# A change to a kernel

A Trainium2 kernel in Tile. Each change is traced through the code before it is run; then its result is given, and at the end why.

## The inputs

From the reference program:

~~~python
D_MODEL = 1024
BATCH = 1
SEQ = 1024
DEPTH = 2
CTX_LEN = 256
GRID_W = 64
D_MIX = D_MODEL
D_SSD = D_MIX // 2
SSD_HEAD_DIM = 64
SSD_HEADS = D_SSD // SSD_HEAD_DIM
SSD_GROUPS = 2
SSD_HPG = SSD_HEADS // SSD_GROUPS
SSD_STATE = 128
SSD_CONV = 3
SSD_CHUNK = 128
D_S5 = D_MIX - D_SSD
S5_CH = 16
S5_GROUPS = D_S5 // S5_CH
S5_STATE = 64
FFN_CONV = 3
D_FF = 2816
XBC_DIM = D_SSD + 2 * SSD_GROUPS * SSD_STATE
D_PROJ = D_SSD + XBC_DIM + 2 * SSD_HEADS + D_S5
NORM_EPS = 1e-6
kernel_name = 'hybrid_bidir_ssd_s5_flow_block'
~~~

The reference program's inputs, by name, type and shape:

~~~text
x: float32 [1, 1024, 1024]
c: float32 [1, 1024]
ctx: float32 [1, 256, 1024]
c_ctx: float32 [1024]
w_ada: float32 [2, 1024, 6144]
b_ada: float32 [2, 6144]
g_pre_mix: float32 [2, 1024]
g_post_mix: float32 [2, 1024]
g_pre_ffn: float32 [2, 1024]
g_post_ffn: float32 [2, 1024]
w_in: float32 [2, 1024, 2064]
ssd_conv_w: float32 [2, 3, 1024]
ssd_conv_b: float32 [2, 1024]
ssd_dt_bias: float32 [2, 2, 8]
ssd_a_log: float32 [2, 2, 8]
ssd_d: float32 [2, 8]
ssd_norm_g: float32 [2, 512]
s5_a_re: float32 [2, 2, 32, 64]
s5_a_im: float32 [2, 2, 32, 64]
s5_log_dt: float32 [2, 2, 32]
s5_b_re: float32 [2, 32, 64, 16]
s5_b_im: float32 [2, 32, 64, 16]
s5_c_re: float32 [2, 32, 16, 64]
s5_c_im: float32 [2, 32, 16, 64]
s5_d: float32 [2, 512]
s5_glu_w: float32 [2, 512, 512]
s5_glu_b: float32 [2, 512]
w_out: float32 [2, 1024, 1024]
ffn_w_up: float32 [2, 1024, 5632]
ffn_conv_w: float32 [2, 3, 5632]
ffn_conv_b: float32 [2, 5632]
ffn_w_down: float32 [2, 2816, 1024]
~~~

## The kernel

This version passes the check below. Parts that the changes do not touch are left out, as marked.

~~~python
import math
from contextlib import ExitStack
import concourse.bass as bass
import concourse.tile as tile
from concourse import mybir
from concourse._compat import with_exitstack
F32 = mybir.dt.float32
F32R = mybir.dt.float32r
I32 = mybir.dt.int32
AF = mybir.ActivationFunctionType
OP = mybir.AluOpType
AX = mybir.AxisListType
P = 128
D = 1024
KT = D // P
SEQ = 1024
CTX = 256
TOK = SEQ + CTX
DEPTH = 2
NCH = TOK // P
NG = 32
GP = 16
NS = 64
CH = 16
T8 = 8
GAP = 2
CA = TOK // 8 + GAP
EPS = 1e-6
MAGIC = 12582912.0
HB = 640
# ... lines 31 to 47 left out
class Kern:
# ... lines 49 to 52 left out
        self.bg, self.fg, self.late, self.flags, self.fgn, self.ytb = [], [], [], set(), 1, 2
    def pools(self):
        tc, ctx = self.tc, self.ctx
        self.const = ctx.enter_context(tc.tile_pool(name="const", bufs=1))
        self.par = ctx.enter_context(tc.tile_pool(name="par", bufs=2))
# ... lines 58 to 62 left out
        self.dram = ctx.enter_context(tc.tile_pool(name="dram", bufs=1, space=bass.MemoryType.DRAM))
    def pool(self, name, bufs=1, **kw):
        return self.tc.tile_pool(name=name, bufs=bufs, reuse_waits="tile", **kw)
    def tick(self, n=1):
        for _ in range(n):
            late, self.late = self.late, []
            for k, f in late:
                if k:
                    self.late.append((k - 1, f))
                else:
                    f()
            for _ in range(self.fgn):
                while self.fg and next(self.fg[0], StopIteration) is StopIteration:
                    self.fg.pop(0)
            while self.bg:
                it = self.bg.pop(0)
                if next(it, StopIteration) is not StopIteration:
                    self.bg.append(it)
                    break
    def defer(self, k, f):
        self.late.append((k, f))
# ... lines 84 to 87 left out
    def order(self, later, first):
        self.tc.add_manual_dep(later.ins, first.ins.name,
                               mybir.DependencyInfo(mybir.DependencyClass.NoSync, mybir.DependencyReason.DATA),
                               reason="order of a queue")
    def flag(self, name, it):
        self.flags.add(name)
        def run():
            yield from it
            self.flags.discard(name)
        return run()
    def psum(self, name="ps"):
        return self.pss.tile([P, 512], F32, name=name, tag="ps")
    def consts(self):
# ... lines 101 to 103 left out
        self.ident = c.tile([P, P], F32, name="ident")
        nc.vector.tensor_scalar(self.ident, jp, 0.0, None, op0=OP.is_equal)
# ... lines 106 to 112 left out
        self.eye16 = c.tile([P, CH], F32, name="eye16")
        nc.vector.tensor_reduce(self.eye16, self.ident.rearrange("p (b c) -> p c b", c=CH), axis=AX.X, op=OP.add)
        self.sel = c.tile([P, 32], F32, name="sel")
        nc.vector.tensor_reduce(self.sel, self.ident.rearrange("p (j r) -> p r j", r=32),
# ... lines 117 to 140 left out
    def sincos(self, s, c, x, shape):
# ... lines 142 to 153 left out
        for cc in (c2, c3, rest):
            v.scalar_tensor_tensor(r, k, -cc, r, op0=OP.mult, op1=OP.add)
# ... lines 156 to 178 left out
    def s5_tables(self, l, pool, pa):
        nc, I = self.nc, self.I
        v = nc.vector
        lam = self.par.tile([P, 2, 3, 32], F32, name="lam", bufs=1)
        pw = pool.tile([P, 2, 9, 32], F32, name="pw")
        cN = pool.tile([P, 2, GP, CH], F32, name="cN")
        bb = pool.tile([P, 2, 2, GP, CH], F32, name="bb")
        dcol = pool.tile([P, 4], F32, name="dcol")
        if True:
            if True:
# ... lines 189 to 194 left out
                for j, nm in enumerate(("s5_c_re", "s5_c_im")):
                    self.sp.dma_start(crow[:, j], dap(I[nm], l * NG * CH * NS, [[NS, P], [P * NS, 4], [1, NS]]))
# ... lines 197 to 201 left out
                for j in range(2):
                    v.tensor_tensor(rows[:, 2 + j].rearrange("p (a n) -> p a n", a=2),
                                    rows[:, j].rearrange("p (a n) -> p a n", a=2),
                                    step.unsqueeze(2).to_broadcast([32, 2, NS]), op=OP.mult)
                yield
                ps = self.psum()
                for j in range(4):
                    self.pe.transpose(ps[:, j * 32:(j + 1) * 32], rows[:, j], self.ident[:32, :32])
                nl = pa.tile([P, 4, 32], F32, name="nl")
                v.tensor_copy(nl.rearrange("p a b -> p (a b)"), ps[:, :P])
                for j in range(2):
                    ps = self.psum()
                    for b4 in range(4):
                        for h in range(2):
                            self.pe.matmul(ps[h * NS:(h + 1) * NS, b4 * P:(b4 + 1) * P], crow[:, j, b4], self.ident,
                                             start=True, stop=True, tile_position=(0, h * NS))
                    for h in range(2):
                        pp = slice(h * NS, (h + 1) * NS)
                        nc.scalar.copy(cN[pp, j], ps[pp].rearrange("p (g a c) -> p g a c", a=2, c=CH)[:, :, h])
                ps = self.psum()
                self.pe.transpose(ps[:, :4], drow, self.ident[:4, :4])
                v.tensor_copy(dcol, ps[:, :4])
                brow = pa.tile([P, 2, GP, CH], F32, name="brow", tag="big", bufs=2)
                for j, nm in enumerate(("s5_b_re", "s5_b_im")):
                    self.sp.dma_start(brow[:, j], dap(I[nm], l * NG * NS * CH, [[CH, P], [2 * NS * CH, GP], [1, CH]]))
# ... lines 227 to 236 left out
                t1 = pa.tile([P, 4, 32], F32, name="t1")
                for a, b0, n in ((1, 1, 1), (2, 1, 2), (4, 1, 4)):
                    o = slice(a + b0, a + b0 + n)
                    bs = slice(b0, b0 + n)
                    ar = pw[:, 0, a:a + 1].to_broadcast([P, n, 32])
                    ai = pw[:, 1, a:a + 1].to_broadcast([P, n, 32])
                    self.cmul(v, pw[:, 0, o], pw[:, 1, o], ar, ai, pw[:, 0, bs], pw[:, 1, bs], t1[:, :n])
# ... lines 244 to 251 left out
                self.cmul(v, fr[:, 0], fr[:, 1], nr[:, 0], pw[:, 1, 1], nl[:, 0], nr[:, 3], t1[:, 0])
                v.tensor_tensor(fr, fr, nr[:, 2:3].to_broadcast([P, 2, 32]), op=OP.mult)
                yield
                u1 = pa.tile([P, GP, CH], F32, name="u1")
                for d in range(2):
                    fb = lambda j: fr[:, j, d * GP:(d + 1) * GP].unsqueeze(2).to_broadcast([P, GP, CH])
                    self.cmul(v, bb[:, 0, d], bb[:, 1, d], fb(0), fb(1), brow[:, 0], brow[:, 1], u1)
                sq = pa.tile([P, 2, 32], F32, name="sq")
                l8 = pw[:, 0, 8], pw[:, 1, 8]
                self.cmul(v, sq[:, 0], sq[:, 1], *l8, *l8, t1[:, 0])
                for i, (re, im) in enumerate((l8, (sq[:, 0], sq[:, 1]))):
                    v.tensor_copy(lam[:, i, 0], re)
                    v.tensor_scalar(lam[:, i, 1], im, -1.0, None, op0=OP.mult)
                    v.tensor_copy(lam[:, i, 2], im)
        T = dict(lam=lam, wt=self.dram.tile([P, GP, 2, 2, P], F32, name=f"wt{l}"),
                 ct=self.dram.tile([P, NG, 3 * P], F32, name=f"ct{l}"))
        self.T[l] = T
        return pw, cN, bb, dcol
    def s5_powers(self, par, j, n, rev, dg, G):
        a = par[0][:, j, 0:n, dg:dg + G]
# ... lines 272 to 278 stand in the diff
        def put(w, gs, d):
            ps = self.psum()
# ... lines 281 to 357 stand in the diff
                              dap(kk, (7 - s) * CH, [[240, CH], [240 * CH, NG], [1, P]]))
    def s5_inputs(self, T, X, ut, pool):
        nc = self.nc
        nxt = None
        for i in range(9):
            cur, nxt = nxt, []
            if i < 8:
                U = pool.tile([P, 4, CA], F32, name="U4", bufs=2)
                self.sp.dma_start(U, ut[:, 4 * i:4 * i + 4])
                nxt.append(U)
                for g in (2 * i, 2 * i + 1):
                    W = pool.tile([P, 2, 2, P], F32, name="tabW", bufs=3)
                    self.sp.dma_start(W, T["wt"][:, g])
                    nxt.append(W)
            if i:
                for q in range(2):
                    g = 2 * i - 2 + q
                    for d in range(2):
                        ps = self.psum()
                        pv = ps[:, :2 * CA].rearrange("p (j c) -> p j c", j=2)
                        for j in range(2):
                            for h in range(2):
                                self.pe.matmul(pv[h * NS:(h + 1) * NS, j], cur[1 + q][:, d, j, h * NS:(h + 1) * NS],
                                               cur[0][:, 2 * q + h], start=True, stop=True, tile_position=(0, h * NS))
                        nc.scalar.copy(X[:, :, d * GP + g, 1 - d:1 - d + CA], pv)
                if i % 2 == 0:
                    for d in range(2):
                        self.s5_pairs(T, X, d, i // 2 - 1, False, pool)
            yield
    def s5_pairs(self, T, X, d, m, post, pool):
        v = self.nc.vector
        cs, n = CA + 1, CA // 2
        o = (d * GP + 4 * m) * cs
        a, b = ((0, 1), (2, 1))[d] if post else ((1, 2), (1, 0))[d]
        def col(c, swap=False):
            return bass.AP(tensor=X.tensor, offset=X.offset + o + c + (32 * cs if swap else 0),
                           ap=[list(X.ap[0]), [-32 * cs if swap else 32 * cs, 2], [cs, 4], [2, n]])
        lam = T["lam"][:, 0, :, d * GP + 4 * m:d * GP + 4 * m + 4].unsqueeze(3)
        lm = [lam[:, 0:1].to_broadcast([P, 2, 4, n]), lam[:, 1:3].to_broadcast([P, 2, 4, n])]
        t = pool.tile([P, 2, 4, n], F32, name="sp")
        for j in range(2):
            v.tensor_tensor(t, col(a, j == 1), lm[j], op=OP.mult)
            v.tensor_tensor(col(b), col(b), t, op=OP.add)
    def s5_scan(self, T, X, pool):
        v = self.nc.vector
        cs = CA + 1
        def col(cf, cb, swap=False):
            return bass.AP(tensor=X.tensor, offset=X.offset + cf + (32 * cs if swap else 0),
                           ap=[list(X.ap[0]), [-32 * cs if swap else 32 * cs, 2], [GP * cs + cb - cf, 2], [cs, GP]])
        lam = T["lam"][:, 1].rearrange("p r (d g) -> p r d g", d=2)
        lm = lam[:, 0:1].to_broadcast([P, 2, 2, GP]), lam[:, 1:3]
        nc_ = CTX // T8
        for s in range(CA // 2 - GAP // 2):
            if s == 0:
                continue
            if s < nc_ // 2:
                cf, cb = 2 * s + 2, nc_ - 2 - 2 * s
            else:
                cf = 2 * s + GAP + 2
                cb = CA - 2 - (2 * s - nc_)
            if s == nc_ // 2:
                v.tensor_copy(X[:, :, 0:GP, nc_ + GAP], X[:, :, 0:GP, nc_])
                v.tensor_copy(X[:, :, GP:, CA], X[:, :, GP:, 0])
# ... lines 421 to 427 stand in the diff
            yield
    def s5_save(self, X, xh, d):
        tail = self.sp.tail
        for h in range(2):
            for j in range(2):
                i = self.sp.dma_start(xh[:, h, j * NS:(j + 1) * NS, d].rearrange("g n c -> n g c"),
                                      X[h * NS:(h + 1) * NS, j, d * GP:(d + 1) * GP, d:d + CA])
                self.order(i, tail)
    def s5_out(self, T, ut, xh, yd, pool, c0=0):
        nc = self.nc
        n = CA - c0
        L = {}
        for q in range(GP + 2):
            if q < GP:
                C = self.unit(4 * P, name="tabC").rearrange("p (g d m) -> p g d m", g=2, d=2)
                self.sp.dma_start(C.rearrange("p g d m -> p g (d m)"), T["ct"][:, 2 * q:2 * q + 2, :2 * P])
                if q % 2 == 0:
                    K = self.unit(4 * P, name="tabK").rearrange("p (g m) -> p g m", g=4)
                    self.sp.dma_start(K, T["ct"][:, 2 * q:2 * q + 4, 2 * P:])
                    U = self.unit(4 * CA, name="U4").rearrange("p (g c) -> p g c", c=CA)
                    self.sp.dma_start(U, ut[:, 2 * q:2 * q + 4])
                H = self.unit(4 * CA, name="H").rearrange("p (h d c) -> p h d c", h=2, d=2)
# ... lines 450 to 456 left out
            if q % 4 == 0:
                Y = pool.tile([P, 8, CA], F32, name="Y8")
            r = 2 * (q % 2)
            ps = self.psum()
            pv = ps[:, :2 * CA].rearrange("p (j c) -> p j c", j=2)
# ... lines 462 to 466 left out
            nc.scalar.copy(Y[:, r:r + 2, c0:], pv[:, :, c0:])
            if q % 4 == 3:
                for t in range(T8):
                    self.sp.dma_start(dap(yd, ((q // 4) * P * T8 + t) * CA + c0,
                                          [[T8 * CA, CH], [CH * T8 * CA, 8], [1, n]]),
                                      Y[t * CH:(t + 1) * CH, :, c0:])
            yield
    def params(self, l, q):
        nc, I, par = self.nc, self.I, self.par
        v = nc.vector
        pr = self.prs[l] = {}
        rows = par.tile([P, P], F32, name="rows", tag="rows", bufs=1)
# ... lines 479 to 487 left out
        ps = self.psum()
        self.pe.transpose(ps[:, :r], rows[:r], self.ident[:r, :r])
        cols = par.tile([P, r], F32, name="cols")
# ... lines 491 to 494 left out
        fc = par.tile([P, 4 * nt], F32, name="fcols")
        for i in range(2):
            fr = par.tile([P, P], F32, name="frows", tag="rows", bufs=1)
# ... lines 498 to 504 left out
            ps = self.psum()
            self.pe.transpose(ps[:, :n], fr[:n], self.ident[:n, :n])
# ... lines 507 to 509 left out
        small = par.tile([P, 40], F32, name="small")
# ... lines 511 to 516 left out
        ea = par.tile([P, 16], F32, name="ea")
        self.vexp(ea, small[:, 16:32], (P, 16))
        pr["ea"] = ea
        pr["hglu_b"] = par.tile([P, 4], F32, name="hglu")
        v.tensor_scalar(pr["hglu_b"], pr["s5_glu_b"], 0.5, None, op0=OP.mult)
    def cond(self):
# ... lines 523 to 526 left out
        ps = self.psum()
        self.pe.transpose(ps[:, :16], rows, self.ident[:16, :16])
# ... lines 529 to 532 left out
    def ada(self, l, pr, blocks, tags, ahead, gap=0):
        nc, v = self.nc, self.nc.vector
        if "ada" not in pr:
            pr["ada"] = self.par.tile([P, 48, 2], F32, name="ada")
        w = self.I["w_ada"]
        nb = len(blocks)
        todo = [(i, k2) for i in range(nb) for k2 in range(4)]
        raws, ps = {}, None
        for n in range(len(todo) + ahead):
# ... lines 542 to 547 left out
            if n >= ahead:
                i, k2 = todo[n - ahead]
                raw = raws.pop(n - ahead)
                if ps is None:
                    ps = self.psum()
                for kk in range(2):
                    k = 2 * k2 + kk
                    j = k % 4
                    self.pe.matmul(ps[32 * j:32 * j + 32], self.cv[:, k, 30 - 2 * i:62 - 2 * i], raw[:, kk],
                                   start=i == 0 and k < 4, stop=i == nb - 1 and k >= 4, tile_position=(0, 32 * j))
            for _ in range(1 + gap):
                yield
        sb = self.wp.tile([P, 512], F32, name="adas", tag="adaw", bufs=1)
        nc.scalar.copy(sb, ps)
        yield
        ps = self.psum()
        m = 2 * nb
# ... lines 565 to 567 left out
        v.tensor_tensor(pr["ada"][:, c0:c0 + 4 * nb].rearrange("p (i j) r -> p i j r", j=4),
                        ps[:, :4 * m].rearrange("p (j i r) -> p i j r", j=4, r=2),
                        pr["b_ada"][:, c0:c0 + 4 * nb].rearrange("p (i j) -> p i j", j=4).unsqueeze(3)
                        .to_broadcast([P, nb, 4, 2]), op=OP.add)
    def modvec(self, pr, which):
        v, par = self.nc.vector, self.par
        a = pr["ada"]
        def g(nm):
            return pr[nm].unsqueeze(2).to_broadcast([P, 8, 2])
        if which in ("A1", "A2"):
            s0, gn = (8, "g_pre_mix") if which == "A1" else (32, "g_pre_ffn")
            t = par.tile([P, 8, 2], F32, name=which)
            v.tensor_scalar(t, a[:, s0:s0 + 8], 1.0, None, op0=OP.add)
            v.tensor_tensor(t, t, g(gn), op=OP.mult)
        else:
            s0, gn = (16, "g_post_mix") if which == "G1" else (40, "g_post_ffn")
            t = par.tile([P, 8, 2], F32, name=which)
            v.tensor_tensor(t, a[:, s0:s0 + 8], g(gn), op=OP.mult)
        pr[which] = t
    def split(self, src, nk, n=P, eng=None):
# ... lines 588 to 593 left out
        nc.scalar.copy(hi[:, :m], raw[:, :m])
# ... lines 595 to 607 left out
    def stats(self, xs, n, pool, bufs=3):
# ... lines 609 to 618 left out
        ps = self.psum()
# ... lines 620 to 625 left out
        for j0 in range(0, nt, 4):
            m = min(4, nt - j0)
            ps = self.psum()
            for j in range(m):
                self.pe.matmul(ps[:, j * P:(j + 1) * P], rs[:, j0 + j:j0 + j + 1].to_broadcast([P, P]), self.ident,
                                 start=True, stop=True)
            nc.scalar.copy(R[:, j0 * P:(j0 + m) * P], ps[:, :m * P])
# ... lines 633 to 636 left out
    def prenorm(self, xs, blk, R, A, B, out, pool, eng=None):
        nc, v = self.nc, self.nc.vector
        t0, n, _ = blk
# ... lines 640 to 646 left out
    def split_act(self, t, n, eng=None):
        hi, lo = self.unit(n, F32R, "ahi"), self.unit(n, F32R, "alo")
        self.nc.scalar.copy(hi, t)
        (eng or self.nc.vector).tensor_tensor(lo, t, hi.bitcast(F32), op=OP.subtract)
        return hi, lo
    def postnorm(self, xs, blk, G, pool, save):
        nc, v = self.nc, self.nc.vector
        t0, n, _ = blk
        R = yield from self.stats(xs, n, pool)
        for k in range(KT):
# ... lines 657 to 659 left out
            for sl, r in self.segs(t0, n):
                v.scalar_tensor_tensor(xs[k][:, sl], xs[k][:, sl], G[:, k, r:r + 1], xk[:, sl], op0=OP.mult, op1=OP.add)
# ... lines 662 to 664 left out
    def load_block(self, blk, pool):
        nc = self.nc
        t0, n, _ = blk
        xt = pool.tile([P, KT, HB], F32, name="xt", tag="big", bufs=2)
        for j in range(n // P):
# ... lines 670 to 674 left out
            for h in range(2):
                ps = self.psum()
                for k in range(4):
                    self.pe.transpose(ps[:, k * P:(k + 1) * P], t[:, (4 * h + k) * P:(4 * h + k + 1) * P], self.ident)
                nc.scalar.copy(xt[:, 4 * h:4 * h + 4, j * P:(j + 1) * P], ps.rearrange("p (k t) -> p k t", k=4))
        return [xt[:, k] for k in range(KT)]
    def save_block(self, xs, blk):
        t0, n, _ = blk
        for k in range(KT):
            self.sp.dma_start(self.xd[:, k, t0:t0 + n], xs[k])
    def store_out(self, xs, blk, pool):
        nc = self.nc
        t0, n, _ = blk
        for j in range(n // P):
            for h in range(2):
                ps = self.psum()
                for k in range(4):
                    self.pe.transpose(ps[:, k * P:(k + 1) * P], xs[4 * h + k][:, j * P:(j + 1) * P], self.ident)
                ob = pool.tile([P, 512], F32, name="ob", tag="nt")
                nc.scalar.copy(ob, ps)
# ... lines 695 to 698 left out
    def proj(self, w, H, parts):
        for b, o, n in parts:
# ... lines 701 to 703 left out
            self.tick()
    def proj_first(self, ws, a):
        o = [[(t0, n, self.psm.tile([P, 512], F32, name="mm")[:, :n]) for t0, n in BLK0[0][2]] for _ in ws]
        for k in range(KT):
            for (whi, wlo), pieces in zip(ws, o):
                for t0, n, ps in pieces:
                    self.mm3(ps, (whi[:, k:k + 1], wlo[:, k:k + 1]), a[k:k + 1], slice(t0, t0 + n), k == 0, k == KT - 1)
        def it(pieces):
            for t0, n, ps in pieces:
                yield 0, t0, n, ps
                self.tick()
        return [it(p) for p in o]
# ... lines 716 to 722 stand in the diff
            nc.scalar.copy(ub[:, :, c:c + n // T8], ps.rearrange("p (c t) -> p t c", t=T8))
        def put():
            for g in range(8):
                self.sp.dma_start(dap(ut, (8 * m + g) * CA, [[NG * CA, CH], [CH * NG * CA, T8], [1, CA]]),
                                  ub[g * CH:(g + 1) * CH])
        self.defer(0, put)
    def proj_dt(self, l, H, parts, dtT):
        nc, g = self.nc, self.nc.gpsimd
        raw = self.wp.tile([P, KT, 16], F32, name="rawdt", tag="raw")
        self.sp.dma_start(raw, self.win(l, 1536, 16))
# ... lines 733 to 736 left out
        for d in range(2):
            s = slice(32 * d, 32 * d + 8)
            nc.scalar.copy(dhi[:, :, s], raw[:, :, 8 * d:8 * d + 8])
            g.tensor_tensor(dlo[:, :, s], raw[:, :, 8 * d:8 * d + 8], dhi[:, :, s].bitcast(F32), op=OP.subtract)
        for _, t0, n, ps in self.proj((dhi, dlo), H, parts):
            h = t0 // HB
            nc.scalar.copy(dtT[64 * h:64 * h + 64, t0 - h * HB:t0 - h * HB + n], ps[:64])
    def proj_z(self, l, H, m, w, parts, xbc, pool, tanh=False):
        nc = self.nc
        for _, t0, n, ps in self.proj(w, H, parts):
# ... lines 747 to 754 left out
            self.defer(0, lambda t0=t0, n=n, zb=zb: self.sp.dma_start(xbc[m, :, t0:t0 + n], zb))
            yield
    def conv(self, raw, o, n, i, tok, xbc, pr, pool, pp):
# ... lines 758 to 760 left out
        for a in range(0, n, m):
# ... lines 762 to 765 left out
            for k in (1, 2):
                x = raw[:, b + k:b + k + c]
                if pp:
                    p = pp.tile([P, 384], F32, name="cvp")[:, :c]
# ... lines 770 to 774 left out
            self.defer(1, lambda t=t, a=a, c=c: self.sp.dma_start(xbc[4 + i, :, tok + a:tok + a + c], t))
    def proj_conv(self, l, H, i, parts, xbc, pr, halo, pool, pp, src=None):
# ... lines 777 to 779 left out
        for b in range(2):
# ... lines 781 to 792 left out
            for _, t0, n, ps in src or self.proj(w, H, part):
                p0 = t0 - HB + 2 if b else (1 if t0 < CTX else o + 1 + t0 - CTX)
                nc.scalar.copy(cv[:, p0:p0 + n], ps)
            if b:
                self.conv(cv, 0, HB + 1, i, HB - 1, xbc, pr, pool, pp)
            else:
                if ctx:
                    self.conv(cv, 0, CTX, i, 0, xbc, pr, pool, pp)
                n = HB - CTX
                self.conv(cv, o, n - 1, i, CTX, xbc, pr, pool, pp)
                g.tensor_copy(halo[:, i], cv[:, o + n - 1:o + n + 1])
    def ssd_pre(self, dtT, pr, cumr, keep, pool, S):
        nc, v = self.nc, self.nc.vector
        W = NCH * 16
        pvs = []
        for j0, m in ((0, 3), (3, 2)):
            ps = self.psum()
            for j in range(m):
                self.pe.transpose(ps[:, j * P:(j + 1) * P], dtT[:, (j0 + j) * P:(j0 + j + 1) * P], self.ident)
# ... lines 812 to 814 left out
        v3 = lambda t: t.rearrange("p (c k) -> p c k", k=16)
        x, e, s, t, q = mk("dt_x"), mk("dt_e"), mk("dt_s"), mk("dt_t"), mk("dt_q")
        for c0, m, pv in pvs:
            for d in range(2):
                v.tensor_tensor(v3(x)[:, c0:c0 + m, 8 * d:8 * d + 8], pv[:, :, 32 * d:32 * d + 8],
                                pr["dt_bias"][:, None, 8 * d:8 * d + 8].to_broadcast([P, m, 8]), op=OP.add)
        v.scalar_tensor_tensor(t, x, -1.0, x, op0=OP.mult, op1=OP.min)
        self.vexp(e, t, (P, W), pool)
        v.tensor_scalar(t, e, 2.0, None, op0=OP.add)
        v.reciprocal(s, t)
        v.tensor_tensor(s, s, e, op=OP.mult)
        v.tensor_tensor(q, s, s, op=OP.mult)
        v.tensor_scalar(t, q, 2.0 / 17, None, op0=OP.mult)
        for i in (15, 13, 11, 9, 7, 5, 3):
            v.scalar_tensor_tensor(t, t, 2.0 / i, q, op0=OP.add, op1=OP.mult)
        v.scalar_tensor_tensor(t, t, 2.0, s, op0=OP.add, op1=OP.mult)
# ... lines 831 to 837 stand in the diff
        for d in range(2):
            self.pe.matmul(v3(ps[:, :W])[:, :, 8 * d:8 * d + 8], self.tri[:, d], v3(dA)[:, :, 8 * d:8 * d + 8],
                             start=True, stop=True)
        cum = mk("cum")
        v.tensor_copy(cum, ps[:, :W])
        yield
        ps = self.psum()
        self.pe.matmul(ps[:, :W], self.ones, dA, start=True, stop=True)
        etot = keep.tile([P, W], F32, name="etot")
        te = keep.tile([P, W], F32, name="te")
# ... lines 848 to 855 left out
        ps = self.psum()
        self.pe.transpose(ps[:, :P], cum[:, :P], self.ident)
        self.pe.transpose(ps[:W - P, P:2 * P], cum[:, P:], self.ident)
# ... lines 859 to 861 left out
        g = lambda a: a.rearrange("p (c d h) -> p c d h", c=NCH, d=2)
# ... lines 863 to 866 left out
    def ssd_xe(self, xs, c, d, S, pool):
        xe = pool.tile([P, 8, 64], F32, name="xe", tag="yt", bufs=self.ytb)
        self.nc.gpsimd.tensor_tensor(xe, xs.rearrange("p (h e) -> p h e", h=8),
                                     S["te"][:, c, d].unsqueeze(2).to_broadcast([P, 8, 64]), op=OP.mult)
        return xe
    def ssd_sum(self, bt, xe):
        ps = self.psum()
# ... lines 874 to 877 left out
    def ssd_state(self, cs, S, xbc, dr, pool):
# ... lines 879 to 881 left out
        for t in range(len(cs) + 3):
# ... lines 883 to 887 left out
            if 0 <= t < len(cs):
                c, xb = cs[t], XB.pop(t)
                xt = XT[t] = pool.tile([P, 768], F32, name="xs", bufs=3)
                ps = self.psum()
                for i in range(4):
                    self.pe.transpose(ps[:, i * P:(i + 1) * P], xb[:, i], self.ident)
                nc.scalar.copy(xt[:, :512], ps)
                ps = self.psum()
                for i in range(2):
                    self.pe.transpose(ps[:, i * P:(i + 1) * P], xb[:, 4 + i], self.ident)
                nc.scalar.copy(xt[:, 512:], ps[:, :2 * P])
# ... lines 899 to 901 left out
            if 0 <= t < len(cs):
                c, xt = cs[t], XT.pop(t)
                self.sp.dma_start(dr["xt"][c], xt)
                if c != 2:
                    hb = self.ssd_chain(self.ssd_sum(xt[:, 512:], XE.pop(t)), hb, c, 1, S, pool, "hb")
                    self.defer(1, lambda c=c, hb=hb: self.sp.dma_start(dr["hb"][c], hb))
            yield
    def ssd_chain(self, cur, prev, c, d, S, pool, tag):
# ... lines 910 to 912 left out
        et = S["etot"][:, c, d].unsqueeze(2).to_broadcast([P, 8, 64])
        if prev is None:
            nc.scalar.copy(h, cur)
        elif d:
            t = pool.tile([P, 512], F32, name="hs", tag="yt", bufs=self.ytb)
            nc.scalar.copy(t, cur)
# ... lines 919 to 939 left out
    def ssd_first(self, C, hf, S, xbc, dr, pool):
# ... lines 941 to 943 left out
        if c < NCH - 1:
            hf = self.ssd_chain(self.ssd_sum(xt[:, 512:], self.ssd_xe(xt[:, :512], c, 0, S, pool)), hf, c, 0, S, pool, "hf")
        if "R" in C:
# ... lines 947 to 949 left out
            if c != 1:
                C["hb"] = pool.tile([P, 512], F32, name="hbl", bufs=2)
                self.sp.dma_start(C["hb"], dr["hb"][0 if c == NCH - 1 else c + 1])
            cb = self.psum()
            for g in range(2):
                self.pe.matmul(cb[:, g * P:(g + 1) * P], C["bc"][:, g], C["bc"][:, 2 + g], start=True, stop=True)
# ... lines 956 to 967 left out
        if "R" in C:
            M, E = C["R"]
            v.tensor_tensor(M, M, E, op=OP.add)
            for g in range(2):
                v.tensor_tensor(M[:, 4 * g:4 * g + 4], M[:, 4 * g:4 * g + 4],
                                cb[:, None, g * P:(g + 1) * P].to_broadcast([P, 4, P]), op=OP.mult)
        return hf
    def ssd_second(self, C, pr, yp, pool):
        nc, v = self.nc, self.nc.vector
        M, xs, bc = C["R"][0], C["xt"], C["bc"]
        yd = self.psum()
        for h in range(8):
            o = (h % 2) * 64
            self.pe.matmul(yd[o:o + 64, (h // 2) * P:(h // 2 + 1) * P], xs[:, h * 64:(h + 1) * 64], M[:, h],
                             start=True, stop=True, tile_position=(0, o))
        v4 = lambda a: a.rearrange("p (k t) -> p k t", k=4)
        Y = pool.tile([P, 4, P], F32, name="Y", tag="yt", bufs=self.ytb)
        nc.gpsimd.tensor_tensor(Y, C["xf"], pr["dcol"].unsqueeze(2).to_broadcast([P, 4, P]), op=OP.mult)
        v.tensor_tensor(Y, v4(yd), Y, op=OP.add)
        off = [(hp, ec) for hp, ec in zip((C["hf"], C["hb"]), C["ec"]) if hp is not None]
        for hp, ec in off:
            yo = self.psum()
# ... lines 990 to 994 left out
    def ssd_norm(self, yp, tok, xbc, Y, blks, pr, pool):
# ... lines 996 to 1000 left out
        R = yield from self.stats([yp[:, k] for k in range(4)], 2 * P, pool, 2)
        for b, (t0, n, _) in enumerate(blks):
# ... lines 1003 to 1009 left out
    def s5_gate(self, l, yd, t0, segs, pieces, Y, pr):
        nc, v = self.nc, self.nc.vector
        tot = sum(n for _, n in segs)
        G, GS = [], []
        for k in range(4):
            g = self.unit(tot, name="g5")
            for o, n in segs:
                c0 = (t0 + o) // T8 + (GAP if t0 + o >= CTX else 0)
                self.sp.dma_start(g[:, o:o + n].rearrange("p (t c) -> p t c", t=T8),
                                  yd[k * P:(k + 1) * P, :, c0:c0 + n // T8])
            G.append(g)
        yield
        for k in range(4):
            nc.scalar.activation(G[k], G[k], AF.Gelu_apprx_tanh)
            GS.append(self.split_act(G[k], tot))
        yield
        for m in range(4):
            w = self.split(dap(self.I["s5_glu_w"], l * 512 * 512 + m * P, [[512, P], [P * 512, 4], [1, P]]), 4, eng=nc.gpsimd)
            s = self.unit(tot, name="sg")
            for si, o, n in pieces:
# ... lines 1030 to 1032 left out
                v.scalar_tensor_tensor(s[:, o:o + n], s[:, o:o + n], 1.0, G[m][:, o:o + n], op0=OP.add, op1=OP.mult)
            for o, n in segs:
                nc.scalar.activation(Y[4 + m][:, o:o + n].rearrange("p (c t) -> p c t", t=T8),
                                     s[:, o:o + n].rearrange("p (t c) -> p c t", t=T8), AF.Copy, scale=0.5)
            yield
    def wout(self, l, blk, y, new, mt):
        nc = self.nc
        a = [self.split_act(y[k], blk[1]) for k in range(KT)]
        for m in range(KT):
# ... lines 1042 to 1044 left out
            for o, n in blk[2]:
                ps = self.psm.tile([P, 512], F32, name="mm")[:, :n]
                self.mm3(ps, w, a, slice(o, o + n))
                nc.scalar.copy(out[:, o:o + n], ps)
            yield
    def ffn(self, l, blk, h2, new, pr, pool, ng):
# ... lines 1051 to 1061 left out
        def up_tile(j):
            half = []
            for s in range(2):
# ... lines 1065 to 1080 left out
                self.tick()
# ... lines 1082 to 1084 left out
            nc.scalar.copy(g[:, 0], half[0])
            v.tensor_tensor(g[:, 1], half[0], g[:, 0].bitcast(F32), op=OP.subtract)
            return g[:, 0], g[:, 1]
        G, acc = {}, []
        for gi, grp in enumerate(groups):
            for j in grp:
                if j not in G:
                    G[j] = up_tile(j)
            if gi + 1 < ng:
                j = groups[gi + 1][0]
                G[j] = up_tile(j)
            for m in range(KT):
# ... lines 1097 to 1100 left out
                self.tick()
                for o, c in pieces:
                    ps = self.psm.tile([P, 512], F32, name="mm")[:, :c]
                    self.mm3(ps, w, [G[j] for j in grp], slice(o, o + c))
                    if gi == 0:
                        nc.scalar.copy(acc[m][:, o:o + c], ps)
# ... lines 1107 to 1109 left out
    def mods(self, l, cbs, which, par=False, gap=0):
        if par:
            yield from self.params(l, self.sp)
        yield from self.ada(l, self.prs[l], cbs, ("adaw",), 1, gap)
        for w in which:
            self.modvec(self.prs[l], w)
    def chain(self, l, blk, mt, out, pool):
        pr = self.prs[l]
        yield from self.postnorm(mt, blk, pr["G1"], pool, True)
        R = yield from self.stats(mt, blk[1], pool)
        yield from self.prenorm(mt, blk, R, pr["A2"], pr["ada"][:, 24:32], out, pool)
    def s5_setup(self, l, side, engw, engc):
        pt = self.stack.enter_context(self.pool(f"tp{l}", side=side))
        with self.pool(f"s5a{l}", side=side) as pa:
            tp = yield from self.s5_tables(l, pt, pa)
        with self.pool(f"tab{l}", side=side) as pb:
            yield from self.s5_tabw(l, self.T[l], tp, pb, engw)
            for _ in range(4):
                yield
            yield from self.s5_tabc(l, self.T[l], tp, pb, engc)
    def open_keep(self, l):
        es = ExitStack()
        return es, es.enter_context(self.pool(f"keep{l}", side="right"))
    def layer(self, l, H):
        nc, dr = self.nc, self.dram
        pr = self.prs[l]
# ... lines 1136 to 1138 left out
        yd = dr.tile([512, T8, CA], F32, name=f"yd{l}")
        xh = dr.tile([GP, 2, P, 2, CA], F32, name=f"xh{l}")
        ut = dr.tile([P, NG, CA], F32, name=f"ut{l}")
        xbc = dr.tile([12, P, TOK], F32, name=f"xbc{l}")
        ds = dict(xt=dr.tile([NCH, P, 768], F32, name=f"xt{l}"), hb=dr.tile([NCH, P, 512], F32, name=f"hb{l}"),
                  cum=dr.tile([NCH * 16, P], F32, name=f"cum{l}"))
        p0, p1 = [[(b, o, n) for o, n in BLK0[b][2]] for b in range(2)]
        pz = [(0, CTX, HB - CTX)] + p1 if last else p0 + p1
        halo = self.par.tile([P, 8, 2], F32, name="halo")
        lefts, es = ExitStack(), ExitStack()
        rights, keep = self.open_keep(l) if l else self.keep0
        S = {}
        with self.inp0 if l == 0 else ExitStack() as es0:
            pool = self.pin if l == 0 else es0.enter_context(self.pool(f"in{l}", side="right"))
            conv = lambda i, p, pp=None, src=None: self.proj_conv(l, H, i, p, xbc, pr, halo, pool, pp, src)
            for i in range(4):
                conv(i, p0, None, self.first.pop(0) if l == 0 and i < 2 else None)
            if l:
                while self.fg:
                    self.tick()
                self.flush()
                self.before.close()
                self.fgn = 1
            T = self.T[l]
            dtT = self.unit(HB, name="dtT")
        with self.pool(f"u{l}") as pu:
# ... lines 1165 to 1178 stand in the diff
                conv(4, p0 + p1)
                conv(5, p0 + p1)
                while "in" in self.flags:
                    self.tick()
            nc.gpsimd.memset(X[:, :, 0:GP, 0], 0.0)
            def recur():
                yield from self.s5_scan(T, X, px)
                for d in range(2):
                    for m in range(4):
                        self.s5_pairs(T, X, d, m, True, post)
                        yield
            scan = recur()
            def go(n):
                for _ in range(n):
                    next(scan, None)
            post = lefts.enter_context(self.pool(f"sp{l}"))
            with self.pool(f"cp{l}") as pp, self.pool(f"pre{l}") as p2:
                sg = self.ssd_pre(dtT, pr, ds["cum"], keep, p2, S)
                next(sg)
                for i in (6, 7):
                    conv(i, pz, pp)
                    next(sg, None)
                    go(14)
                next(sg, None)
            with self.pool(f"cq{l}", 2) as pp:
# ... lines 1204 to 1215 stand in the diff
            ws = [wz(0), wz(1)]
            st = self.ssd_state([1, 0] + list(range(NCH - 1, 1, -1)), S, xbc, ds, p3)
            self.fg, self.fgn = [st], 2
            for _ in self.proj_z(l, H, 0, ws[0], pz, xbc, pool):
                pass
            for d in range(2):
                self.s5_save(X, xh, d)
            for _ in self.proj_z(l, H, 1, ws[1], pz, xbc, pool):
                pass
            while self.fg:
                self.tick()
            self.flush()
        lefts.close()
        pool = rights.enter_context(self.pool(f"ssda{l}", side="right"))
        first = 0 if not last else 2
        C = {c: self.ssd_loads(c, ds, xbc, c >= first, pool) for c in range(first + 2)}
        self.fgn = 1
        Y, mt = [], []
        def work():
            with self.pool(f"zb{l}") as p2:
                for m in (2, 3):
                    yield from self.proj_z(l, H, m, wz(m), pz, xbc, p2, True)
                self.flush()
            for _, n, _ in blks:
                Y.append([self.unit(n, name="Y") for _ in range(KT)])
            with self.pool(f"so{l}") as p2:
                yield from self.s5_out(T, ut, xh, yd, p2, CTX // T8 + GAP if last else 0)
            for b, (t0, n, ps) in enumerate(blks):
                sg = ps if b == 0 else [(0, n)]
                yield from self.s5_gate(l, yd, t0, sg, [(0, o, c) for o, c in ps], Y[b], pr)
        bg = work()
        def fill(it, n):
            for _ in range(n):
                next(it, None)
        pl = pool
        pool = rights.enter_context(self.pool(f"ssd{l}", side="right"))
        self.ytb = 3
        hf, norms = None, []
        for t in range(NCH + 2):
            if t + 1 < NCH and t + 1 not in C:
                C[t + 1] = self.ssd_loads(t + 1, ds, xbc, t + 1 >= first, pl)
            if t < NCH:
# ... lines 1258 to 1261 left out
            if first <= c < NCH:
# ... lines 1263 to 1275 left out
        rights.close()
        pn = es.enter_context(self.pool(f"n{l}", 3))
        pm = es.enter_context(self.pool(f"m{l}", 8))
# ... lines 1279 to 1281 left out
        for _ in range(7):
# ... lines 1283 to 1286 left out
        self.before = es
        self.stack = fs = ExitStack()
        pg = fs.enter_context(self.pool(f"f{l}", 2))
        self.fgn = 2
        self.fg = [self.chain(l, blks[1], mt1, H2[1], pn)]
        if not last:
            self.bg += [self.flag("A1", self.mods(1, range(4), ("A1",), True)),
                        self.s5_setup(1, "right", (g, g), (g, g))]
        self.fcb = 4 if last else 3
        H = [[], []]
        def finish(b, acc):
            blk = blks[b]
            yield from self.postnorm(acc, blk, pr["G2"], pn, not last)
            if last:
                yield from self.store_out(acc, blk, pn)
            else:
                R = yield from self.stats(acc, blk[1], pn)
                yield from self.prenorm(acc, blk, R, self.prs[1]["A1"], self.prs[1]["ada"], H[b], pn)
        for b, blk in enumerate(blks):
            acc = self.ffn(l, blk, H2[b], new, pr, pg, 3 if last else 5)
            if not last:
                while "A1" in self.flags:
                    self.tick()
                if b == 0:
                    self.bg.append(self.mods(1, range(4, 12), ("G1", "A2", "G2")))
            self.fg.append(finish(b, acc))
        while self.bg or last and self.fg:
            self.tick()
        self.flush()
        fs.close()
        return H
    def run(self):
# ... lines 1319 to 1321 left out
        self.xd = self.dram.tile([P, KT, TOK], F32, name="xd")
        self.prs = [None] * 2
        self.T = [None] * 2
        H = [[], []]
        v, g = nc.vector, nc.gpsimd
        self.keep0 = self.open_keep(0)
        self.tabs = ExitStack()
        pt = self.tabs.enter_context(self.pool("tp0", side="right"))
        def run(it):
            try:
                while True:
# ... lines 1333 to 1339 stand in the diff
            self.cond()
            par = self.params(0, g)
            next(par)
            it = self.ada(0, self.prs[0], range(4), ("raw", "wlo", "adaw", "raw", "wlo"), 5)
            for _ in range(3):
                next(it)
            xt = self.load_block(BLK0[0], pool)
            for _ in range(5):
                next(it)
            next(par)
            st = self.stats(xt, HB, p2)
            next(st)
            for _ in range(3):
                next(it)
            next(st)
            for _ in range(3):
                next(it)
            R = run(st)
# ... lines 1358 to 1360 left out
            ws = [self.split(self.win(0, (4 + i) * P), KT, eng=g) for i in range(2)]
            run(self.prenorm(xt, BLK0[0], R, *a, H[0], p2, g))
            self.first = self.proj_first(ws, H[0])
            tb = self.s5_tables(0, pt, pa)
            next(tb)
            xt1 = self.load_block(BLK0[1], pool)
            st = self.stats(xt1, HB, p2)
            next(st)
            run(par)
            next(tb)
            R = run(st)
            tp = run(tb)
# ... lines 1373 to 1383 stand in the diff
            H = self.layer(l, H)
        self.before.close()
@with_exitstack
def tile_flow_block(ctx: ExitStack, tc: tile.TileContext, ins, out):
    Kern(ctx, tc, ins, out).run()
_INS = ["x", "c", "ctx", "c_ctx", "w_ada", "b_ada", "g_pre_mix", "g_post_mix", "g_pre_ffn", "g_post_ffn",
        "w_in", "ssd_conv_w", "ssd_conv_b", "ssd_dt_bias", "ssd_a_log", "ssd_d", "ssd_norm_g",
        "s5_a_re", "s5_a_im", "s5_log_dt", "s5_b_re", "s5_b_im", "s5_c_re", "s5_c_im", "s5_d",
        "s5_glu_w", "s5_glu_b", "w_out", "ffn_w_up", "ffn_conv_w", "ffn_conv_b", "ffn_w_down"]
_OUTS = [((1, SEQ, D), "float32")]
def kernel(**inputs):
# ... lines 1395 to 1397 left out
    from concourse import mybir as _mybir
    from concourse.bass_utils import run_bass_kernel_spmd as _run
# ... lines 1400 to 1413 left out
~~~

## The check

Each version is built for the chip and then run in the instruction-level simulator with its race detector on. The run must end, and the outputs must be finite and agree with the reference within bounds. A version can fail by a data race, a semaphore race, a deadlock, NaN or inf, wrong values, a read of memory that it has not written, or a refusal by the build. The simulator fills memory that was never written with NaN and refuses most reads of bytes that still belong to an earlier tile. Tile gives a tile its slot at its first write; tiles of one tag take their slots in the order in which the code first writes them, while other ready work may be reordered; a deadlock over slots is found when the kernel is built. The race detector takes semaphore waits and drains, with what follows from them, as order. Queue order serves between TensorE's matmuls and transposes, except in the row-tile case below; on another engine it does not order a compute instruction's write after an earlier compute instruction's read, whatever the distance. It also counts as data races, when nothing orders them, two engines on one PSUM bank and 32-partition quadrant, reads included; two matmuls from different row tiles of one tiling mode into one bank and quadrant; and two Pool instructions in which different Q7 cores both read or both write the same 16 partitions, the cores being counted from each operand's start partition. A wait on an engine's compute instruction covers its earlier compute instructions. Most reads of SBUF or PSUM bytes last written under another tensor's name are refused, padding included.

## Change 1, to the kernel above

~~~diff
--- before.py
+++ after.py
@@ -272,7 +272,7 @@
         if rev:
             a = a[:, ::-1]
         return a.rearrange("p k g -> p g k").unsqueeze(3).to_broadcast([P, G, n, CH])
-    def s5_tabw(self, l, T, par, pool, engs):
+    def s5_tabw(self, l, T, par, pool, engs, nb=2, lag=0):
         nc = self.nc
         pw, cN, bb, dcol = par
         G = 2
@@ -281,77 +281,84 @@
             for g in range(G):
                 for j in range(2):
                     self.pe.transpose(ps[:, (2 * g + j) * P:(2 * g + j + 1) * P],
-                                        w[j][:, g].rearrange("p k c -> p (k c)"), self.ident)
-            ws = pool.tile([P, G, 2 * P], F32, name="ws")
+                                      w[j][:, g].rearrange("p k c -> p (k c)"), self.ident)
+            ws = pool.tile([P, G, 2 * P], F32, name="ws", bufs=1 if nb == 2 else 3)
             nc.scalar.copy(ws.rearrange("p g n -> p (g n)"), ps)
             self.defer(1, lambda: self.sp.dma_start(T["wt"][:, gs, d].rearrange("p g j n -> p g (j n)"), ws))
         for e in range(GP // G):
             for d in range(2):
                 gs = slice(G * e, G * e + G)
                 dg = d * GP + G * e
-                w = [pool.tile([P, G, 9, CH], F32, name=f"w{j}", bufs=2)[:, :, :8] for j in range(2)]
+                w = [pool.tile([P, G, 9, CH], F32, name=f"w{j}", bufs=nb)[:, :, :8] for j in range(2)]
                 t = pool.tile([P, G, 9, CH], F32, name=f"t{d}")[:, :, :8]
                 bq = lambda j: bb[:, j, d, gs].unsqueeze(2).to_broadcast([P, G, 8, CH])
                 self.cmul(engs[d], w[0], w[1], self.s5_powers(par, 0, 8, d == 0, dg, G),
                           self.s5_powers(par, 1, 8, d == 0, dg, G), bq(0), bq(1), t)
-                self.defer(0, lambda w=w, gs=gs, d=d: put(w, gs, d))
+                self.defer(lag, lambda w=w, gs=gs, d=d: put(w, gs, d))
                 yield
-    def s5_tabc(self, l, T, par, pool, engs):
+    def s5_tabc(self, l, T, par, pool, engs, nb=2, lag=0):
         nc, v = self.nc, self.nc.vector
         pw, cN, bb, dcol = par
         ct = T["ct"]
         kk = self.dram.tile([NG, CH, 15 * CH], F32, name=f"kk{l}")
         G = 2
-        bds = pool.tile([P, 2, 2, 4, 2, CH], F32, name="bds", tag="ws")
-        nc.gpsimd.memset(bds, 0.0)
-        def put(cc, pk, d, g0, e):
+        bds = [pool.tile([P, 2, 2, 4, 2, CH], F32, name="bds", tag="ws", bufs=1 if nb == 2 else 3)
+               for _ in range(2 if lag else 1)]
+        for bd in bds:
+            nc.gpsimd.memset(bd, 0.0)
+        st = {}
+        def store(cc, d, g0):
             k1 = 0 if d else 1
             for j in range(2):
                 for h in range(2):
                     self.sp.dma_start(dap(ct, (j * NS * NG + 2 * g0 + h) * 3 * P + d * P,
                                           [[NG * 3 * P, NS], [2 * 3 * P, G], [1, P]]),
                                       cc[j][h * NS:(h + 1) * NS, :, k1:k1 + 8].rearrange("p g k c -> p g (k c)"))
+        def put(cc, bd, q, d, e):
+            if e == 0:
+                st["pk"] = self.psum()
+            pk = st["pk"]
             k0 = 1 if d else 0
             for g in range(G):
                 i = G * e + g
                 for j in range(2):
-                    self.pe.matmul(pk[32 * i:32 * i + 32, :P],
-                                     bds[:, d, j, i].rearrange("p a c -> p (a c)"),
-                                     cc[j][:, g, k0:k0 + 8].rearrange("p k c -> p (k c)"),
-                                     start=j == 0, stop=j == 1, tile_position=(0, 32 * i))
-        def fold(pk, kks, q, d):
+                    self.pe.matmul(pk[32 * i:32 * i + 32, :P], bd[:, d, j, i].rearrange("p a c -> p (a c)"),
+                                   cc[j][:, g, k0:k0 + 8].rearrange("p k c -> p (k c)"),
+                                   start=j == 0, stop=j == 1, tile_position=(0, 32 * i))
+            if e == 0:
+                return
             pkv = pk[:, :P].rearrange("p (k c) -> p k c", c=CH)
             if d == 0:
+                kks = st["kks"] = pool.tile([P, 15, CH], F32, name="kks")
                 v.tensor_copy(kks[:, 7:15], pkv)
                 v.scalar_tensor_tensor(kks[:, 7], self.eye16, dcol[:, q:q + 1], kks[:, 7], op0=OP.mult, op1=OP.add)
             else:
+                kks = st["kks"]
                 v.tensor_copy(kks[:, 0:7], pkv[:, 0:7])
                 v.tensor_tensor(kks[:, 7], pkv[:, 7], kks[:, 7], op=OP.add)
                 self.defer(1, lambda: self.sp.dma_start(dap(kk, q * P * 240, [[240, P], [1, 240]]),
                                                         kks.rearrange("p k c -> p (k c)")))
         for q in range(4):
-            kks = pool.tile([P, 15, CH], F32, name="kks")
+            bd = bds[q % len(bds)]
             for d in range(2):
                 eng = engs[d]
                 for h in range(2):
                     pp = slice(h * NS, (h + 1) * NS)
-                    nc.scalar.copy(bds[pp, d, :, :, h, :], bb[pp, :, d, 4 * q:4 * q + 4])
-                pk = self.psum()
+                    nc.scalar.copy(bd[pp, d, :, :, h, :], bb[pp, :, d, 4 * q:4 * q + 4])
                 for e in range(2):
                     g0 = 4 * q + G * e
                     gs = slice(g0, g0 + G)
                     dg = d * GP + g0
                     t = pool.tile([P, G, 9, CH], F32, name=f"t{d}")
-                    cc = [pool.tile([P, G, 9, CH], F32, name=f"w{j}", bufs=2) for j in range(2)]
+                    cc = [pool.tile([P, G, 9, CH], F32, name=f"w{j}", bufs=nb) for j in range(2)]
                     cq = lambda j: cN[:, j, gs].unsqueeze(2).to_broadcast([P, G, 9, CH])
                     self.cmul(eng, cc[0], cc[1], self.s5_powers(par, 0, 9, d == 1, dg, G),
                               self.s5_powers(par, 1, 9, d == 1, dg, G), cq(0), cq(1), t)
                     eng.tensor_scalar(cc[1], cc[1], -1.0, None, op0=OP.mult)
-                    self.defer(0, lambda cc=cc, pk=pk, d=d, g0=g0, e=e: put(cc, pk, d, g0, e))
-                    if e == 1:
-                        self.defer(0, lambda pk=pk, kks=kks, q=q, d=d: fold(pk, kks, q, d))
+                    self.defer(min(lag, 1), lambda cc=cc, d=d, g0=g0: store(cc, d, g0))
+                    self.defer(lag, lambda a=(cc, bd, q, d, e): put(*a))
                     yield
-        for _ in range(4):
+        for _ in range(4 + 4 * lag):
             yield
         for s in range(T8):
             self.sp.dma_start(ct[s * CH:(s + 1) * CH, :, 2 * P:],
@@ -421,7 +428,9 @@
             cur = col(cf, cb)
             t1 = pool.tile([P, 2, 2, GP], F32, name="sc1", bufs=2)
             t2 = pool.tile([P, 2, 2, GP], F32, name="sc2", bufs=2)
-            v.tensor_tensor(t1, col(cf - 2, cb + 2), lm[0], op=OP.mult)
+            i = v.tensor_tensor(t1, col(cf - 2, cb + 2), lm[0], op=OP.mult)
+            if s == 1:
+                self.order(i, self.after)
             v.tensor_tensor(t2, col(cf - 2, cb + 2, True), lm[1], op=OP.mult)
             v.tensor_tensor(cur, cur, t1, op=OP.add)
             v.tensor_tensor(cur, cur, t2, op=OP.add)
@@ -716,7 +725,7 @@
     def proj_u(self, l, H, m, parts, ut, pool):
         nc = self.nc
         w = self.split(self.win(l, 1552 + m * P), KT, eng=nc.gpsimd)
-        ub = pool.tile([P, T8, CA], F32, name="ub")
+        ub = pool.tile([P, T8, CA], F32, name="ub", bufs=2)
         nc.gpsimd.memset(ub[:, :, CTX // T8:CTX // T8 + GAP], 0.0)
         for _, t0, n, ps in self.proj(w, H, parts):
             c = t0 // T8 + (GAP if t0 >= CTX else 0)
@@ -831,7 +840,7 @@
         dt = mk("dt")
         v.scalar_tensor_tensor(dt, x, 0.0, t, op0=OP.max, op1=OP.add)
         dA = x
-        v.scalar_tensor_tensor(v3(dA), v3(dt), -1.0, pr["ea"][:, None, :].to_broadcast([P, NCH, 16]),
+        self.after = v.scalar_tensor_tensor(v3(dA), v3(dt), -1.0, pr["ea"][:, None, :].to_broadcast([P, NCH, 16]),
                                op0=OP.mult, op1=OP.mult)
         yield
         ps = self.psum()
@@ -1165,14 +1174,18 @@
             for m in range(4):
                 self.proj_u(l, H, m, p0 + p1, ut, pu)
             self.proj_dt(l, H, p0 + p1, dtT)
+            while "tabs" in self.flags:
+                self.tick()
             self.flush()
+        if l == 0:
+            self.tab.close()
+            self.tabs.close()
+        self.fgn = 1
         px = lefts.enter_context(self.pool(f"X{l}"))
         X = px.tile([P, 2, 32, CA + 1], F32, name="X")
         with self.pool(f"inb{l}", side="right") as pool:
             conv = lambda i, p, pp=None: self.proj_conv(l, H, i, p, xbc, pr, halo, pool, pp)
             with self.pool(f"si{l}") as pu:
-                while "tabw" in self.flags:
-                    self.tick()
                 it = self.s5_inputs(T, X, ut, pu)
                 next(it)
                 self.fg.insert(0, self.flag("in", it))
@@ -1204,12 +1217,8 @@
                 for i in range(4):
                     conv(i, p1, pp)
                     go(10)
-            while "tabs" in self.flags:
-                self.tick()
             self.flush()
             go(200)
-        if l == 0:
-            self.tabs.close()
         wz = lambda m: self.split(self.win(l, m * P), KT, eng=g)
         with self.pool(f"za{l}", side="right") as pool, self.pool(f"st{l}") as p3:
             self.ytb = 3
@@ -1333,7 +1342,6 @@
                     next(it)
             except StopIteration as e:
                 return e.value
-        ptab = self.tabs.enter_context(self.pool("tab0", side="right"))
         self.inp0 = ExitStack()
         self.pin = self.inp0.enter_context(self.pool("in0", side="right"))
         with self.pool("r0", side="right") as pool, self.pool("nr0", 3, side="right") as p2, self.pool("s5a0") as pa:
@@ -1373,11 +1381,14 @@
             run(self.prenorm(xt1, BLK0[1], R, *a, H[1], p2))
             self.save_block(xt, BLK0[0])
             self.save_block(xt1, BLK0[1])
+        self.tab = ExitStack()
+        ptab = self.tab.enter_context(self.pool("tab0"))
         def tabs():
-            self.fgn = 2
-            yield from self.flag("tabw", self.s5_tabw(0, self.T[0], tp, ptab, (g, v)))
-            self.fgn = 1
-            yield from self.s5_tabc(0, self.T[0], tp, ptab, (g, v))
+            a = 0, self.T[0], tp, ptab, (g, v), 6, 2
+            yield from self.s5_tabw(*a)
+            yield from self.s5_tabc(*a)
+        self.fgn = 2
+        self.fg = [self.flag("tabs", tabs())]
         self.fg = [self.flag("tabs", tabs())]
         self.bg = [self.mods(0, range(4, 12), ("G1", "A2", "G2"), False, 1)]
         for l in range(DEPTH):
~~~

### Trace

1. Hunks in order.
- `s5_tabw` gains `nb=2, lag=0`. Tag `ws` gets 1 or 3 slots, `w0`/`w1` get `nb`, and the put is deferred by `lag`.
- `s5_tabc` gets the same parameters. `bds` becomes a list of one or two tiles under tag `ws`; `store` is split from `put`; `fold` merges into `put`; `pk` and `kks` live in `st`; the closing yields become `4 + 4 * lag`.
- `s5_scan` adds a NoSync edge at `s == 1` from `self.after`, which `ssd_pre` now sets.
- `ub` gets two slots.
- `layer` waits for "tabs" inside `u{l}`, then closes `tab` and `tabs`; the old waits and close go.
- `run` opens `tab0` on the left, later, with `nb=6, lag=2`, `fgn=2`, and assigns `fg` twice.

2. Does the doubled `self.fg = [self.flag("tabs", tabs())]` run the tables twice or strand the flag? The first generator is never started, since generator bodies run only on `next`. `self.flags` is a set, and the second `run()` executes `self.flags.discard(name)`. One run, one discard.

3. Tick arithmetic. `tick` runs late work first, then two foreground steps. Step s therefore falls in tick ceil(s/2): `s5_tabw` is steps 1–16 (ticks 1–8), `s5_tabc` steps 17–32 (ticks 9–16). `defer(2, f)` made in tick t becomes 1 at t+1, 0 at t+2, and runs at t+3.

4. Do six `w` slots suffice for this lag? Step 7 (tick 4) reuses the slot of step 1, whose put is traced in the late phase of tick 4, ahead of the cmul. Step 17 (tick 9) reuses step 11 (tick 6, put at tick 9). Step 32 (tick 16) reuses step 26 (tick 13, put at tick 16). `store` has lag 1, so it runs at t+2, also earlier. Every release is traced before the reuse.

5. Tag `ws`, three slots. A put at tick t defers its DMA by 1, which lands at t+2. Puts of ticks 4 and 5 make four tiles, so the fourth waits for DMA 1, traced at tick 6. That DMA needs only the first copy, so the wait closes on independent work.

6. Could `bds` deadlock against late `ws` tiles? Puts 11 and 12 run at tick 9 before the memsets; puts 13–16 come at ticks 10 and 11, after them. bds0 and bds1 take the slots freed by ws10 and ws11 (DMAs at ticks 10 and 11); ws13 takes that of ws12. Both `bds` stay live nearly to the end, so ws14, ws15 and ws16 pass in turn through the one remaining slot: ws14 needs DMA 13 (tick 12), ws15 needs DMA 14 (tick 12), ws16 needs DMA 15 (tick 13). None of these DMAs reads `bds`. Up to three `ps` banks wait meanwhile. The number of `ps` slots is left out, as is the `self.sp` wrapper; the printed edges form no cycle.

7. Is a `bds` half overwritten before its matmuls are traced? q=0 uses steps 17–20; the puts run at ticks 12 (17, 18) and 13 (19, 20). q=2 rewrites bds[0] for d=0 at step 25, in tick 13's foreground phase, and d=1 at step 27, tick 14. The overwrites come after the reads in code order, so dependency tracking sees a write after a read. Off-diagonal halves keep the memset zeros. For layer 1, lag is 0 with one `bds`, and the put runs in the next tick before the next background step.

8. `st["pk"]` and `st["kks"]`: puts run in step order. e=0 allocates the bank and writes quadrants 0 and 1; e=1 writes 2 and 3, then reads all 128 partitions. The two j matmuls of one quadrant use `start=j == 0`, and the groups sit in separate quadrants; the PSUM page of the Trainium skill bounds the `first_mm` clearing to those quadrants. d=0 writes `kks[:, 7:15]`; d=1 writes 0:7 and adds into 7. All 15 are written before the DMA, and its lambda captures the call's own `kks`. The single `kks` slot: q=1's first write is at tick 14 while q=0's DMA is traced at tick 15. That DMA needs only q=0 puts, all earlier, so it closes.

9. Is `kk` complete before `ct[..., 2 * P:]` is loaded from it? Step 32's put is at tick 19 and its DMA at tick 21. Twelve yields are steps 33–44, ending at tick 22; the loads come in tick 23. Layer 1 has four yields at lag 0: put one tick after, DMA two later, loads no earlier than five ticks after.

10. Removed waits. `s5_inputs` reads `T["wt"]`; the "tabw" wait is replaced by the stronger "tabs" wait plus `self.flush()` before it. Pool nesting: right holds keep0, tp0, in0; in0 closes first, then tp0, before `inb0` opens. Left holds tab0, then u0; u0 leaves its `with` before `self.tab.close()`. Nothing in tp0 is used later: `lam` is in `par`, `wt` and `ct` are in DRAM. Reuse of the s5a0 region by tab0 is covered by the pool's release waits.

11. Space. tab0 is about 13.8 + 2.3 + 6.1 + 1.0 KB, some 13 KB above its former size, and `ub` adds 5.2 KB. These are gone before X (2·32·163·4 = 41,728 bytes) opens, a phase that formerly also carried tab0 and tp0 and now has both back. The total cannot be formed, but the phase holding the old larger load shrinks.

12. The scan edge. `next(sg)` precedes any `go`, and the `self.after` line stands before the printed yield after it; lines 812–814 are left out. Both instructions are on VectorE, and the edge runs from earlier to later code. `ssd_pre` reads nothing from the scan, so no cycle. A NoSync edge removes no existing wait. Layer 1 sets its own `self.after` first.

13. `ub` with two slots: `put` closes over its own `ub`, and the memset still fills the gap columns of each new tile. No unwritten column arises.

14. Weighing. No fault was followed to an end. The riskiest new access is the write of ws14–ws16 while both `bds` tiles hold slots of tag `ws`; it closes because `self.defer(1, lambda: self.sp.dma_start(T["wt"]...` frees the third slot independently of `bds`. The unseen SP wrapper and PSUM count leave a small deadlock risk. The forecast is that the version will pass.

Verdict before the run: it passes the check (chance of passing: 80 in 100).

### Result

The version passed the check.

## Why change 1 passed

A near version produced NaN or inf:

~~~text
NonfiniteError: kk0_1427 has 16384 nan elements, 25%
~~~

From that version to this one:

~~~diff
--- before.py
+++ after.py
@@ -359,5 +359,5 @@
                     self.defer(lag, lambda a=(cc, bd, q, d, e): put(*a))
                     yield
-        for _ in range(4 + lag):
+        for _ in range(4 + 4 * lag):
             yield
         for s in range(T8):
~~~

The change could most easily have broken where `kk` is written late and read back. The rule comes from the code: `tick` traces deferred work in a fixed tick, and a load traced before a store gets no wait on it. With `lag` 2 and `self.fgn = 2`, step 32 falls in tick 16. Its `put` runs in tick 19, and the store made by `self.defer(1, lambda: self.sp.dma_start(dap(kk, q * P * 240, ...` is traced in tick 21.

`for _ in range(4 + 4 * lag):` gives twelve yields, steps 33 to 44, so the loads from `kk` come at step 45, tick 23, after that store.

The near version has `range(4 + lag)`, six yields: the loads come at step 39, tick 20, one tick before the last store, though after that of q = 2 (tick 19). The message fits exactly. One load reads `[[240, CH], [240 * CH, NG], [1, P]]`, 16 × 32 × 128 = 65536 elements. The missing q = 3 covers P rows, eight of the 32 groups: 16384 elements, 25%. The name `kk0` fits too: layer 1 uses `lag` 0, where both forms give four yields.

On a chip. No chip run of this version is shown, and a pass in the simulator leaves that open.

The trace in hindsight. Step 9 decided it: put at tick 19, store at tick 21, twelve yields, loads at tick 23, all confirmed on recount; the near version's 25% shows the failure which that margin prevents. The slot and tick counts of steps 4 to 8 also recount correctly.

Step 6 rested partly on left-out lines, the number of `ps` slots and the `self.sp` wrapper. The pass settles that doubt for the build: no slot cycle was found. Step 11 formed no total; the pass shows that the space suffices.

To carry over. When a change delays stores through a deferral queue, count in ticks, with the number of generator steps per tick, when the last store is traced, and check that the loads of that buffer are traced later. More yields alone prove nothing when each tick consumes two.
